# A change to a kernel

A Trainium2 kernel in raw Bass. Each change is traced through the code before it is run; then its result is given, and at the end why.

## The inputs

From the reference program:

~~~python
D_MODEL = 1024
BATCH = 1
SEQ = 256
DEPTH = 2
MEM_LEN = 256
N_EVEN = (DEPTH + 1) // 2
N_ODD = DEPTH // 2
D_FF = 2816
NORM_EPS = 1e-6
ATTN_BLOCK = 128
RET_HEADS = 4
RET_DK = 128
RET_DV = 128
RET_CHUNK = 128
RET_ROPE_BASE = 10000.0
SSM_HEADS = 8
SSM_HEAD_DIM = 64
SSM_D_INNER = SSM_HEADS * SSM_HEAD_DIM
SSM_D_STATE = 64
SSM_GROUPS = 2
SSM_CONV = 4
SSM_CHUNK = 128
SSM_CONV_DIM = SSM_D_INNER + 2 * SSM_GROUPS * SSM_D_STATE
EVEN_SPLITS = (RET_HEADS * RET_DK, RET_HEADS * RET_DK, RET_HEADS * RET_DV, RET_HEADS * RET_DV, SSM_D_INNER, SSM_CONV_DIM, SSM_HEADS)
EVEN_IN = sum(EVEN_SPLITS)
EVEN_MIX = RET_HEADS * RET_DV + SSM_D_INNER
NSA_HEADS = 8
NSA_KV_HEADS = 2
NSA_HEAD_DIM = 64
NSA_CMP_BLOCK = 32
NSA_CMP_STRIDE = 16
NSA_CMP_HIDDEN = 256
NSA_SEL_BLOCK = 64
NSA_TOPN = 16
NSA_WINDOW = 512
NSA_SEL_QBLOCK = 64
NSA_FORCE_SCORE = 1e6
SWA_HEADS = 8
SWA_KV_HEADS = 2
SWA_HEAD_DIM = 64
SWA_WINDOW = 128
ODD_IN = sum(ODD_SPLITS)
XATTN_HEADS = 4
~~~

The reference program's inputs, by name, type and shape:

~~~text
x: float32 [1, 256, 1024]
mem: float32 [1, 256, 1024]
norm_w: float32 [2, 4, 1024]
final_norm_w: float32 [1024]
mem_norm_w: float32 [1024]
ffn_w_gate: float32 [2, 2, 1024, 2816]
ffn_w_up: float32 [2, 2, 1024, 2816]
ffn_w_down: float32 [2, 2, 2816, 1024]
xattn_wq: float32 [2, 1024, 1024]
xattn_wkv: float32 [2, 1024, 2048]
xattn_wo: float32 [2, 1024, 1024]
even_w_in: float32 [1, 1024, 3336]
even_w_out: float32 [1, 1024, 1024]
ssm_conv_w: float32 [1, 4, 768]
ssm_conv_b: float32 [1, 768]
ssm_dt_bias: float32 [1, 8]
ssm_a_log: float32 [1, 8]
ssm_d: float32 [1, 8]
ssm_norm_w: float32 [1, 512]
odd_w_in: float32 [1, 1024, 2072]
odd_w_out: float32 [1, 1024, 1024]
nsa_cmp_pe: float32 [1, 2, 32, 64]
nsa_cmp_w1: float32 [1, 2, 2048, 256]
nsa_cmp_w2: float32 [1, 2, 256, 64]
swa_sinks: float32 [1, 8]
~~~

## The kernel

This version passes the check below. Parts that the changes do not touch are left out, as marked.

~~~python
from contextlib import ExitStack
import numpy as np
import concourse.bass as bass
from concourse import mybir
F32 = mybir.dt.float32
F32R = mybir.dt.float32r
BF16 = mybir.dt.bfloat16
ALU = mybir.AluOpType
ACT = mybir.ActivationFunctionType
AX = mybir.AxisListType
P = 128
SEQ, MEM, D = 256, 256, 1024
TT = SEQ // P
KT = D // P
DFF = 2816
CW = 256
FJ = DFF // CW
CHUNK = KT * CW
EPS = 1e-6
RING = 3
# ... lines 21 to 29 left out
CMP_PAIRS = CMP_BLK // 2
# ... lines 31 to 45 left out
        at, w = CONSTS[name]
# ... lines 47 to 72 left out
        both = np.zeros((P, width))
# ... lines 74 to 92 left out
    at, n = {}, 0
# ... lines 94 to 98 left out
    for layer in range(2):
# ... lines 100 to 123 left out
def build(nc, d, out):
    at, n_chunks = chunk_plan()
    ctx = ExitStack()
    with ctx:
# ... lines 128 to 133 left out
        ps = ctx.enter_context(nc.psum_tensor("ps", [P, 8, 512], F32))
        x = sb("x", [P, TT, D])
        xn = sb("xn", [P, TT, D])
        hT = sb("hT", [P, KT, 2, SEQ], F32R)
        hT_hi, hT_lo = hT[:, :, 0, :], hT[:, :, 1, :]
# ... lines 139 to 143 left out
        w_hi = sb("w_hi", [P, RING, CHUNK], F32R)
        w_lo = sb("w_lo", [P, RING, CHUNK], F32R)
# ... lines 146 to 199 left out
        hi_done = sem("hi_done")
        lo_done = sem("lo_done")
        chunks_used = sem("chunks_used")
# ... lines 203 to 208 left out
        x_weighted, row_weighted, quarter_done, sums_added, scaled = (
            sem(n) for n in ("x_weighted", "row_weighted", "quarter_done", "sums_added", "scaled"))
        consts_made = sem("consts_made")
        small_w_set = sem("small_w_set")
        row_done = sem("row_done")
# ... lines 214 to 220 left out
        hT_done = sem("hT_done")
        x_added = sem("x_added")
# ... lines 223 to 227 left out
        cols_hi_done, half_done = sem("cols_hi_done"), sem("half_done")
# ... lines 229 to 237 left out
        oT_done = sem("oT_done")
        k_read, v_read = sem("k_read"), sem("v_read")
        act_step, dve_step, pool_step = sem("act_step"), sem("dve_step"), sem("pool_step")
        SETS = {("norm", 0, 1): 0, "mix0": 1, ("norm", 0, 2): 2, ("norm", 0, 3): 3, ("norm", 1, 0): 4,
# ... lines 242 to 247 stand in the diff
            return 1 + 4 * layer + i if layer or i else 0
        def keys(layer, i):
            return first_keys[:, :, :] if layer + i == 0 else xk[:, 2 * i:2 * i + 2, :]
        def sum_at(v, t):
# ... lines 252 to 254 left out
        def norm_col(v, k):
            c = (8 if v == 1 else nth(v)) * KT + k
# ... lines 257 to 259 left out
        def pieces_of(name):
# ... lines 261 to 281 left out
            src = d["xattn_wo"][layer] if kind == "wo" else d["even_w_out" if layer == 0 else "odd_w_out"][0]
            return [(("k", D), src[2 * P * i:2 * P * (i + 1), :].rearrange("(k p) c -> p k c", p=P))]
        order = sorted((v, k) for k, v in at.items() if k[0] != "ffn")
# ... lines 285 to 347 left out
        es = even_sems
# ... lines 349 to 391 left out
        KV_BANK = [(4, 3, 3, 5, 6, 5, 7, 4), (4, 4, 4, 3, 3, 3, 3, 4)]
        FILL = {("norm", 0, 1): (0, 0), ("norm", 0, 2): (0, 7), ("norm", 0, 3): (1, 0), ("norm", 1, 0): (1, 1), ("norm", 1, 1): (1, 2),
# ... lines 394 to 398 left out
        PV_AFTER = [1, 3, 4, 5]
        PV_BANK = [7, 7, 7, 0]
# ... lines 401 to 424 left out
        def _(sp):
# ... lines 426 to 435 left out
            def ffn(layer, which, first=False):
# ... lines 437 to 439 left out
                down = d["ffn_w_down"][layer, which].rearrange("(j k p) c -> j p k c", k=2, p=P)
                if first:
                    for q in range(4):
                        ks = slice(2 * q, 2 * q + 2)
# ... lines 444 to 446 left out
                    for kh in range(2):
                        ks = slice(4 * kh, 4 * kh + 4)
# ... lines 449 to 464 left out
                if first:
# ... lines 466 to 468 left out
                    sp.wait_ge(start_done, KT)
                    sp.dma_start(turned_raw, d["memT"][:, :, :]).then_inc(memT_in, 16)
                    tables = small_loads()
                    for j in range(2, 6):
                        turn(j)
                        for dst, src in tables[3 * (j - 2):3 * (j - 1)]:
                            sp.dma_start(dst, src).then_inc(small_in, 16)
                    for j, (a, b) in ((6, (0, 4)), (7, (4, 7))):
                        turn(j)
                        with nc.allow_non_contiguous_dma(reason="a few KB of per-channel columns"):
                            for dst, src in strided_loads()[a:b]:
                                sp.dma_start(dst, src).then_inc(small_in, 16)
# ... lines 481 to 491 left out
            for h in range(2):
                hs = slice(h * 512, (h + 1) * 512)
                sp.wait_ge(scaled, h + 1)
                sp.dma_start(out[0, 0:P, hs], xn[:, 0, hs]).then_inc(out_sent, 16)
            sp.wait_ge(xn_done, 1)
            sp.dma_start(out[0, P:2 * P, 512:], xn[:, 1, 512:]).then_inc(out_sent, 16)
            sp.wait_ge(out_sent, 2 * 16 * TT)
        @block.scalar
        def _(act):
# ... lines 501 to 505 left out
            def hi_upto(limit):
                for n in range(made[0], min(limit, n_chunks)):
                    act.wait_ge(raw_in[n % RING], landed(n))
                    if n >= RING:
                        act.wait_ge(chunks_used, n - RING + 1)
                    for hi, _, src in parts_of(n):
# ... lines 512 to 520 stand in the diff
                                             scale=D ** -0.5, accum_out=msum[:, sum_at(v, t) + h:sum_at(v, t) + h + 1])\
                          .then_inc(sq_done, 1)
            def evac_hi(w, dst, tiles=(0, 1)):
                for t in tiles:
                    for kh in range(2):
                        act.wait_ge(transposed, 4 * w + 2 * t + kh + 1)
# ... lines 527 to 538 stand in the diff
                    nc.scalar.activation(dst[:, k, :], turned_raw[:, k, :], ACT.Copy,
                                         scale=norm_col(v, k)).then_inc(done, 1)
            def hi_half(n, kh):
                cs = slice(kh * CHUNK // 2, (kh + 1) * CHUNK // 2)
                nc.scalar.activation(w_hi[:, n % RING, cs], raw[:, n % RING, cs], ACT.Copy)\
                  .then_inc(hi_done if kh else halves_hi, 1)
                made[0] = n + kh
            def start():
                act.wait_ge(norm_cols_in, 16)
                for q in range(4):
# ... lines 549 to 555 left out
                    nc.scalar.activation(w_hi[:, 0, cs], raw[:, 0, cs], ACT.Copy)\
                      .then_inc(quarters_hi if q < 3 else hi_done, 1)
                act.wait_ge(up_half_in, 16)
                hi_half(1, 0)
                act.wait_ge(raw_in[1], landed(1))
                hi_half(1, 1)
            def row_copy(v, bank):
# ... lines 563 to 574 stand in the diff
                if ("norm", layer, i) in FILL:
                    kv_chunk(*FILL["norm", layer, i])
            def kv_chunk(layer, i):
                if i >= 4:
                    act.wait_ge(chunks_used, at["kv", layer, i] + 1)
                    act.wait_ge(rstd_done, 4)
                    for t in range(TT):
                        ins = nc.scalar.activation(xv[:, t, (i - 4) * CW:(i - 3) * CW],
                                                   ps[:, KV_BANK[layer][i], t * CW:(t + 1) * CW], ACT.Copy,
# ... lines 584 to 586 left out
            def ffn(layer, which):
                f, base = 2 * layer + which, at["ffn", layer, which]
                def gate_out(j, used):
                    act.wait_ge(chunks_used, used)
                    if not isinstance(j, int) or j + f:
                        act.wait_ge(gate_read, j + f * FJ)
                    nc.scalar.activation(gate_lo, ps[:, 0:2, SEQ:], ACT.Copy).then_inc(gate_copied, 1)
# ... lines 594 to 598 left out
                def up_out(j, used):
                    act.wait_ge(chunks_used, used)
                    if not isinstance(j, int) or j + f:
                        act.wait_ge(up_read, j + f * FJ)
                    nc.scalar.activation(up_lo, ps[:, 2:4, SEQ:], ACT.Copy).then_inc(up_copied, 1)
                def hidden(count, dst):
                    act.wait_ge(mult_done, count)
                    nc.scalar.activation(dst, gu.rearrange("p (k c) -> p k c", k=2),
                                         ACT.Copy).then_inc(gu_hi_done, 1)
                def turn(j, between=lambda c: None):
                    def split(m):
                        act.wait_ge(raw_in[m % RING], (j - 1) * 16 + landed(m))
                        act.wait_ge(chunks_used, (j - 1) * 3 + (m - RING + 1))
                        nc.scalar.activation(w_hi[:, m % RING, :], raw[:, m % RING, :], ACT.Copy).then_inc(hi_done, 1)
# ... lines 613 to 619 left out
                    act.wait_ge(chunks_used, j * 3 + (base + 2))
# ... lines 621 to 862 left out
            def unit_exp(u, t):
# ... lines 864 to 867 left out
                for h in range(4):
                    if t == 0:
                        dst, src = od.p0[i][:, h, :], ps[:, 0, h * P:(h + 1) * P]
                    else:
                        dst, src = od.p1[i][:, h, :], ps[:, 1 + h % 2, (h // 2) * SEQ:(h // 2 + 1) * SEQ]
# ... lines 873 to 908 left out
            for i, (t, c0, n) in enumerate(spans):
                act.wait_ge(x_added, 4 * 7 + i + 1)
                sums = msum[:, sum_at(9, 0) + i:sum_at(9, 0) + i + 1] if i < 4 else msq[:, 8:9]
                nc.scalar.activation(squares_out.rearrange("p t h c -> p t (h c)")[:, t, c0:c0 + n], x[:, t, c0:c0 + n],
                                     ACT.Square, scale=D ** -0.5, accum_out=sums).then_inc(sq_done, 1)
            for i, (t, h) in enumerate(BLOCKS[:3]):
# ... lines 915 to 917 left out
                nc.scalar.activation(xn[:, t, hs], xn[:, t, hs], ACT.Copy, scale=rstd[:, t:t + 1]).then_inc(scaled, 1)
            act.wait_ge(scaled, 3)
            act.dma_start(out[0, P:2 * P, 0:512], xn[:, 1, 0:512]).then_inc(out_sent, 16)
        @block.vector
        def _(dve):
# ... lines 923 to 928 left out
            def lo_upto(limit):
                for n in range(made[0], min(limit, n_chunks)):
                    dve.wait_ge(hi_done, n + 1)
                    for hi, lo, src in parts_of(n):
                        ins = V.tensor_tensor(lo, src, hi.bitcast(F32), ALU.subtract)
                    ins.then_inc(lo_done, 1)
                    made[0] = n + 1
            def norm_rows():
                c0, lower, upper = sum_at(9, 0), slice(0, 512), slice(512, 1024)
                dve.wait_ge(x_added, 4 * 8)
                dve.wait_ge(chunks_used, n_chunks)
                xs = x[:, 1, 768:]
                V.scalar_tensor_tensor(xs, ps[:, 0, 0:256], half_rstd[:, 1:2], xs, ALU.mult, ALU.add).then_inc(x_added, 1)
                dve.wait_ge(norm_w_in, 16)
                V.tensor_tensor(xn[:, 1, lower], x[:, 1, lower], norm_w[:, lower], ALU.mult).then_inc(row_weighted, 1)
                dve.wait_ge(sq_done, 4 * 9 + 4)
                step(V.tensor_scalar(msq[:, 9:10], msum[:, c0 + 2:c0 + 3], msum[:, c0 + 3:c0 + 4], EPS, ALU.add, ALU.add))
                dve.wait_ge(sq_done, 4 * 9 + 5)
                V.tensor_tensor(msq[:, 1:2], msq[:, 8:9], msq[:, 9:10], ALU.add).then_inc(sums_added, 1)
                dve.wait_ge(x_added, 4 * 8 + 1)
# ... lines 949 to 961 stand in the diff
            def turned_lo(v, hi, lo, ks, hi_sem, done):
                for k in ks:
                    dve.wait_ge(hi_sem, k + 1)
                    V.scalar_tensor_tensor(lo[:, k, :], turned_raw[:, k, :], norm_col(v, k), hi[:, k, :].bitcast(F32),
                                           ALU.mult, ALU.subtract).then_inc(done, 1)
            def lo_half(n, kh):
                cs = slice(kh * CHUNK // 2, (kh + 1) * CHUNK // 2)
                if kh:
                    dve.wait_ge(hi_done, n + 1)
# ... lines 971 to 974 left out
                if kh:
                    ins.then_inc(lo_done, 1)
                made[0] = n + kh
            def start():
                for q in range(4):
# ... lines 980 to 983 left out
                    else:
                        dve.wait_ge(hi_done, 1)
                    V.tensor_tensor(w_lo[:, 0, cs], raw[:, 0, cs], w_hi[:, 0, cs].bitcast(F32), ALU.subtract)\
                     .then_inc(quarters_lo if q < 3 else lo_done, 1)
                lo_half(1, 0)
                lo_half(1, 1)
            def k_out(layer, i):
                dve.wait_ge(chunks_used, at["kv", layer, i] + 1)
# ... lines 992 to 995 left out
            def evac_lo(w, hi, lo, tiles=(0, 1)):
                for t in tiles:
                    for kh in range(2):
                        dve.wait_ge(hT_hi_done, 2 * t + kh + 1)
                        ks, ts = slice(4 * kh, 4 * kh + 4), slice(t * P, (t + 1) * P)
                        V.tensor_tensor(lo[:, ks, ts], ps[:, 2 * t + kh, :].rearrange("p (k c) -> p k c", c=P),
                                        hi[:, ks, ts].bitcast(F32), ALU.subtract).then_inc(hT_done, 1)
            def oT_lo(count, k0, bank):
                dve.wait_ge(oT_hi_done, count)
                V.tensor_tensor(hT_lo[:, k0:k0 + 2, :], ps[:, bank, :].rearrange("p (a c) -> p a c", a=2),
                                hT_hi[:, k0:k0 + 2, :].bitcast(F32), ALU.subtract).then_inc(oT_done, 1)
# ... lines 1007 to 1027 stand in the diff
                    dve.wait_ge(gate_copied, j + (f * FJ + 1))
                    V.tensor_tensor(gate, gate_lo, ps[:, 0:2, 0:SEQ], ALU.add).then_inc(gate_read, 1)
                def gate_scale(j):
                    dve.wait_ge(gate_read, j + (f * FJ + 1))
                    V.tensor_tensor(gate, gate, rstd_row.unsqueeze(1).to_broadcast([P, 2, SEQ]),
                                    ALU.mult).then_inc(gate_scaled, 1)
                def up_sum(j):
                    dve.wait_ge(up_copied, j + (f * FJ + 1))
                    V.tensor_tensor(up, up_lo, ps[:, 2:4, 0:SEQ], ALU.add).then_inc(up_read, 1)
# ... lines 1037 to 1046 left out
                def turn(j, between=lambda c: None):
                    def split(m):
                        dve.wait_ge(hi_done, (j - 1) * 3 + (m + 1))
                        V.tensor_tensor(w_lo[:, m % RING, :], raw[:, m % RING, :],
                                        w_hi[:, m % RING, :].bitcast(F32), ALU.subtract).then_inc(lo_done, 1)
# ... lines 1052 to 1280 left out
            def odd():
                def read(name, b):
# ... lines 1283 to 1285 left out
                    if name[0] == "q":
                        dst = od.qn if name[1] == "n" else od.qs
# ... lines 1288 to 1295 left out
                    else:
                        j = "swa".index(name)
                        for g in range(2):
                            for par in range(2):
                                gs, at_ = slice(64 * g, 64 * g + 64), slice(64 * par, 64 * par + 64)
# ... lines 1301 to 1324 left out
                for t in range(TT):
                    for par in range(2):
                        src = ps[:, 4, t * 128:(t + 1) * 128].rearrange("p (m n) -> p m n", m=4)
# ... lines 1328 to 1372 left out
            def maxima(u):
                a, g = UNITS[u]
                for t in range(TT):
# ... lines 1376 to 1379 left out
                    if t == 0:
                        src = ps[:, 0, :].rearrange("p (h c) -> p h c", h=4)
                    else:
                        src = ps[:, 1:3, :].rearrange("p b (m c) -> p b m c", m=2)
# ... lines 1384 to 1446 left out
        def _(pool):
# ... lines 1448 to 1456 left out
            def norm(v):
                dst = rstd_mem if v == 1 else rstd
# ... lines 1459 to 1468 left out
            def last_norm():
# ... lines 1470 to 1474 left out
                c0 = sum_at(9, 0)
# ... lines 1476 to 1480 left out
            def even():
# ... lines 1482 to 1485 left out
                for i in range(4):
                    pool.wait_ge(es["rot_read"], i + 1)
                    a, b, c, e = ev.rot
                    dst = ev.q_rot if i < 2 else ev.k_rot
# ... lines 1490 to 1512 left out
                    G.tensor_scalar(ev.ld[:, t, h, :], const("after"),
                                    ev.dta[:, 8 * t + h:8 * t + h + 1], None, ALU.mult).then_inc(es["ld_done"], 1)
# ... lines 1515 to 1522 left out
            for v in range(3, 9):
# ... lines 1524 to 1526 left out
                if v == norm_no(1, 1):
                    pool.wait_ge(hT_done, 4 * SETS["norm", 1, 1] + 4)
# ... lines 1529 to 1533 left out
        def _(pe):
            mm = nc.tensor.matmul
            def product3(dst, l_hi, l_lo, r_hi, r_lo, start, stop):
                mm(dst, l_hi, r_hi, start=start, stop=False)
                mm(dst, l_hi, r_lo, start=False, stop=False)
                return mm(dst, l_lo, r_hi, start=False, stop=stop)
            def cols(w, n, k, width, lo, hi):
                return w[:, n % RING, k * width + lo:k * width + hi]
            def to_features(n, dst, a_hi, a_lo, tiles=(0, 1), col0=0, ks=range(KT)):
                for m in tiles:
                    lo, hi = col0 + m * P, col0 + (m + 1) * P
                    for k in ks:
                        last = product3(dst[:, m * SEQ:(m + 1) * SEQ],
                                        cols(w_hi, n, k, CW, lo, hi), cols(w_lo, n, k, CW, lo, hi),
                                        a_hi[:, k, :], a_lo[:, k, :], k == 0, k == KT - 1)
                return last
            def wide_hi(n, bank0, tiles=(0, 1), ks=range(KT)):
                for m in tiles:
# ... lines 1552 to 1563 stand in the diff
                        last = mm(ps[:, bank0 + m, SEQ:], cols(w_lo, n, k, CW, m * P, (m + 1) * P), hT[:, k, 0, :],
                                  start=False, stop=k == KT - 1)
                return last
            def to_tokens(n, dst, width, a_hi, a_lo, col0=0, tiles=(0, 1), ks=range(KT)):
                for t in tiles:
                    ts = slice(t * P, (t + 1) * P)
                    for k in ks:
                        last = product3(dst[:, t * width:(t + 1) * width], a_hi[:, k, ts], a_lo[:, k, ts],
# ... lines 1572 to 1622 stand in the diff
                        pe.wait_ge(memT_done, KT)
# ... lines 1624 to 1634 stand in the diff
                              start=True, stop=True)
                return last
            def rstd_rows(v, bank):
                pe.wait_ge(rstd_done, 2 * v + 2)
                rows_of(rstd, bank).then_inc(row_mm, 1)
            def small_features(w0, width):
                for k in range(KT):
                    c0 = 2 * (w0 + k * width)
                    last = mm(ps[:, 3, :], small_parts[:, c0:c0 + P], hT[:, k, :, :].rearrange("p a c -> p (a c)"),
                              start=k == 0, stop=k == KT - 1)
                return last
            def small_tokens(src, width, both):
                for t in range(TT):
                    for i in range(2):
                        c0 = i * SEQ + t * P
                        last = mm(ps[:, 3, t * width:(t + 1) * width], src[0:2 * width, c0:c0 + P],
                                  both[0:2 * width, :], start=i == 0, stop=i == 1)
# ... lines 1652 to 1658 stand in the diff
                v = norm_no(layer, 3 * which)
                w = SETS.get(("norm", layer, 3 * which))
                if f == 0:
                    for q in range(4):
                        ks = range(2 * q, 2 * q + 2)
# ... lines 1664 to 1666 left out
                        else:
                            pe.wait_ge(hi_done, 1)
                        wide_hi(0, 0, ks=ks)
                        if q < 3:
                            pe.wait_ge(quarters_lo, q + 1)
                        else:
                            pe.wait_ge(lo_done, 1)
                        last = wide_lo(0, 0, ks=ks)
                    used(last)
                    pe.wait_ge(halves_hi, 1)
                    wide_hi(1, 2, ks=range(4))
                    pe.wait_ge(hi_done, 2)
# ... lines 1679 to 1696 stand in the diff
                    used(wide_lo(base + 1, 2))
                    rstd_rows(v, 5)
                def turn(j, first):
                    n = base + 2
                    pe.wait_ge(gate_read, j + f * FJ)
                    pe.wait_ge(hi_done, j * 3 + (n + 1 - 3))
                    wide_hi(n, 0)
                    pe.wait_ge(lo_done, j * 3 + (n + 1 - 3))
                    used(wide_lo(n, 0))
                    if first and f == 0:
                        rstd_rows(0, 5)
                    pe.wait_ge(up_read, j + f * FJ)
                    pe.wait_ge(hi_done, j * 3 + (n + 2 - 3))
                    wide_hi(n + 1, 2)
                    pe.wait_ge(lo_done, j * 3 + (n + 2 - 3))
                    used(wide_lo(n + 1, 2))
                    pe.wait_ge(lo_done, j * 3 + (n + 3 - 3))
# ... lines 1714 to 1720 left out
                pe.wait_ge(lo_done, n + 1)
                if f < 3:
                    key = ("norm", layer + which, 1 - which)
                    hidden_down((f + 1) * FJ, n, False, True, turn_ahead(norm_no(key[1], key[2]), key))
                else:
                    hidden_down((f + 1) * FJ, n, False, True)
            def kv_half(layer, i, half, ks=range(KT)):
                n, bank = at["kv", layer, i], ps[:, KV_BANK[layer][i], :]
                pe.wait_ge(lo_done, n + 1)
                before = [m for m in range(i) if KV_BANK[layer][m] == KV_BANK[layer][i]]
                if before:
                    pe.wait_ge(*kv_out(layer, before[-1]))
                if i < 4:
                    return to_features(n, bank, memT_hi, memT_lo, tiles=(half,), ks=ks)
                return to_tokens(n, bank, CW, memT_hi, memT_lo, tiles=(half,), ks=ks)
# ... lines 1736 to 1748 stand in the diff
                def project(i):
                    pe.wait_ge(lo_done, wq + i + 1)
                    if i == 3:
                        pe.wait_ge(xs_["q_read"], u + 1)
                    used(to_features(wq + i, ps[:, i % 3, :], hT_hi, hT_lo))
# ... lines 1754 to 1763 left out
                def turned(h):
# ... lines 1765 to 1768 left out
                    bank = (3, 1, 2, 3)[h]
# ... lines 1770 to 1782 left out
                pe.wait_ge(hT_done, 4 * SETS["norm", layer, 2] + 4)
# ... lines 1784 to 1791 left out
                scores(3)
                for h in range(XH):
                    turned(h)
                    if h:
# ... lines 1796 to 1803 stand in the diff
                    n = E + e
                    pe.wait_ge(lo_done, n + 1)
                    if bank_free:
                        pe.wait_ge(es[bank_free[0]], bank_free[1])
                    if e < 3:
                        used(to_features(n, ps[:, e % 3, :], hT_hi, hT_lo))
                    else:
                        used(to_tokens(n, ps[:, e % 3, :], CW, hT_hi, hT_lo))
                pe.wait_ge(hT_done, 4 * SETS["norm", 0, 1] + 4)
# ... lines 1813 to 1899 left out
                for t, bank in enumerate((7, 1)):
                    pe.wait_ge(es["s_done"], t + 1)
                    for h in range(RET_H):
                        last = mm(ps[:, bank, h * P:(h + 1) * P], ev.s[:, t, h, :], ev.v[:, t, h * P:(h + 1) * P],
# ... lines 1904 to 1908 left out
                for h in range(RET_H):
                    last = mm(ps[:, 4, h * P:(h + 1) * P], ev.qT[:, 1, h, :], ev.kv[:, h, :], start=True, stop=True)
                last.then_inc(es["o_mm"], 1)
                pe.wait_ge(es["y_ready"], 2)
# ... lines 1913 to 1919 stand in the diff
                pe.wait_ge(*kv_out(0, 5))
                out_chunks(at["mixout", 0, 0], last_bank=lambda: pe.wait_ge(*kv_out(0, 6)),
                           between=turn_ahead(3, ("norm", 0, 2)))
            def odd():
                def project(name, bank):
                    n = at["odd", name]
                    pe.wait_ge(lo_done, n + 1)
                    if name[0] == "q":
                        last = to_features(n, bank, hT_hi, hT_lo)
# ... lines 1929 to 1940 left out
                pe.wait_ge(hT_done, 4 * SETS["norm", 1, 1] + 4)
                small_features(GATE_AT, 3 * NH).then_inc(os_["gate_mm"], 1)
                for c, name in enumerate(ODD_ORDER):
# ... lines 1944 to 1951 left out
                    if c == 3:
                        pe.wait_ge(os_["read"], 3)
                        pe.wait_ge(*kv_out(1, 2))
                        for kv in range(2):
                            for g in range(2):
                                for t in range(TT):
                                    for par in range(2):
                                        c0 = (2 * kv + g) * P + t * 64
# ... lines 1960 to 1966 left out
                def compress(i):
# ... lines 1968 to 1970 left out
                    for k in range(8):
                        pair = 8 * half + k
                        c0 = (kv * CMP_PAIRS + pair) * 64
# ... lines 1974 to 2004 left out
                for t in range(TT):
                    for m in range(4):
                        c0 = 128 * t + 32 * m
# ... lines 2008 to 2019 left out
                for u in range(6):
                    i, half = UNIT_FILL[u]
                    if u < 5:
                        scores(u + 1)
                        ks = range(KT)
                    else:
                        kv_half(1, i, half, range(3))
                        ks = range(3, KT)
# ... lines 2028 to 2044 left out
                out_chunks(at["mixout", 1, 0], lambda i: pe.wait_ge(oT_done, OT_BASE["odd"] + i + 1),
                           between=turn_ahead(7, ("norm", 1, 2)))
            def scores(u):
# ... lines 2048 to 2054 left out
                def head(e, t, last=False):
# ... lines 2056 to 2059 left out
                    c0 = (e // 2) * SEQ
# ... lines 2061 to 2081 left out
            def turned(u):
# ... lines 2083 to 2088 left out
                for b in range(3):
                    pe.wait_ge(os_["p_done"], 2 * u + min(b, 1) + 1)
                    for h in range(4):
                        src = od.p0[i][:, h, :] if b == 0 else od.p1[i][:, h, (b - 1) * P:b * P]
                        last = nc.tensor.transpose(ps[:, 4 + b, h * P:(h + 1) * P], src, ident)
                    last.then_inc(os_["p_T"], 1)
            def values(r):
                u, bank = PV_AFTER[r], PV_BANK[r]
# ... lines 2097 to 2164 left out
~~~

## The check

Each version is built for the chip and then run in the instruction-level simulator with its race detector on. The run must end, and the outputs must be finite and agree with the reference within bounds. A version can fail by a data race, a semaphore race, a deadlock, NaN or inf, wrong values, a read of memory that it has not written, or a refusal by the build. The simulator fills memory that was never written with NaN and refuses most reads of bytes that still belong to an earlier tile.

## Change 1, to the kernel above

~~~diff
--- before.py
+++ after.py
@@ -242,6 +242,13 @@
                 ("norm", 1, 1): 5, ("norm", 1, 2): 6, ("norm", 1, 3): 7}
         HALF_DONE = {0: 2, 4: 4, 5: 6, 6: 8, 8: 10}
         BLOCKS = [(0, 0), (0, 1), (1, 0), (1, 1)]
+        TURN_ORDER = {("norm", 1, 3): [(0, 0), (1, 0), (0, 1), (1, 1)]}
+        def turn_order(key):
+            return TURN_ORDER[key] if key in TURN_ORDER else BLOCKS
+        TURN_BANKS = {(0, 0): (2, 3), (1, 0): (0, 1), (0, 1): (4, 6), (1, 1): (5, 2)}
+        def turned_at(t, kh, k, key):
+            bank, c = (TURN_BANKS[t, kh][k // 2], k % 2) if key in TURN_ORDER else (2 * t + kh, k)
+            return ps[:, bank, c * P:(c + 1) * P]
         def nth(v):
             return v - 1 if v else 0
         def norm_no(layer, i):
@@ -512,9 +519,9 @@
                         ins = nc.scalar.activation(hi, src, ACT.Copy)
                     ins.then_inc(hi_done, 1)
                     made[0] = n + 1
-            def squares(v, src, ready, tiles=(0, 1)):
+            def squares(v, src, ready, tiles=(0, 1), halves=(0, 1)):
                 for t in tiles:
-                    for h in range(2):
+                    for h in halves:
                         ready(t, h)
                         squared = squares_out[:, t, h, :] if v < 2 or v == 9 else xn[:, t, h * 512:(h + 1) * 512]
                         nc.scalar.activation(squared, src[:, t, h * 512:(h + 1) * 512], ACT.Square,
@@ -527,12 +534,12 @@
                         nc.scalar.activation(dst[:, 4 * kh:4 * kh + 4, t * P:(t + 1) * P],
                                              ps[:, 2 * t + kh, :].rearrange("p (k c) -> p k c", c=P),
                                              ACT.Copy).then_inc(hT_hi_done, 1)
-            def weighted_hi(v, w, blocks):
+            def weighted_hi(v, key, blocks):
                 for t, kh in blocks:
-                    act.wait_ge(transposed, 4 * w + 2 * t + kh + 1)
+                    act.wait_ge(transposed, 4 * SETS[key] + turn_order(key).index((t, kh)) + 1)
                     for k in range(4):
                         nc.scalar.activation(hT_hi[:, 4 * kh + k, t * P:(t + 1) * P],
-                                             ps[:, 2 * t + kh, k * P:(k + 1) * P], ACT.Copy,
+                                             turned_at(t, kh, k, key), ACT.Copy,
                                              scale=norm_col(v, 4 * kh + k)).then_inc(cols_hi_done, 1)
             def turned_hi(v, dst, ks, done):
                 for k in ks:
@@ -563,12 +570,20 @@
                 act.wait_ge(row_mm, nth(v) + 1)
                 nc.scalar.activation(rstd_row, ps[:, bank, 0:SEQ], ACT.Copy).then_inc(row_read, 1)
             def norm(layer, i):
-                v = norm_no(layer, i)
+                v, key = norm_no(layer, i), ("norm", layer, i)
+                order = turn_order(key)
                 def added(t, h):
-                    act.wait_ge(x_added, 4 * (v - 2) + 2 * t + h + 1)
-                for t in range(TT):
-                    weighted_hi(v, SETS["norm", layer, i], BLOCKS[2 * t:2 * t + 2])
-                    squares(v, x, added, tiles=(t,))
+                    act.wait_ge(x_added, 4 * (v - 2) + order.index((t, h)) + 1)
+                if key in TURN_ORDER:
+                    weighted_hi(v, key, order[:1])
+                    squares(v, x, added, tiles=(0,), halves=(0,))
+                    weighted_hi(v, key, order[1:])
+                    squares(v, x, added, tiles=(0,), halves=(1,))
+                    squares(v, x, added, tiles=(1,))
+                else:
+                    for t in range(TT):
+                        weighted_hi(v, key, order[2 * t:2 * t + 2])
+                        squares(v, x, added, tiles=(t,))
                 if v == 2:
                     act.wait_ge(mem_row_mm, 1)
                     nc.scalar.activation(mem_row[:, :], ps[:, 5, 0:MEM], ACT.Copy).then_inc(mem_row_done, 1)
@@ -949,13 +964,16 @@
                 dve.wait_ge(rstd_done, 2 * 9 + 2)
                 V.scalar_tensor_tensor(xn[:, 1, upper], x[:, 1, upper], rstd[:, 1:2], norm_w[:, upper],
                                        ALU.mult, ALU.mult).then_inc(xn_done, 1)
-            def weighted_lo(v, w, blocks):
+            def weighted_lo(v, key, blocks):
                 for t, kh in blocks:
-                    b = 2 * t + kh
-                    dve.wait_ge(cols_hi_done, 16 * (nth(v) - 1) + 4 * b + 4)
+                    at_ = turn_order(key).index((t, kh))
+                    if key not in TURN_ORDER:
+                        dve.wait_ge(cols_hi_done, 16 * (nth(v) - 1) + 4 * at_ + 4)
                     for k in range(4):
+                        if key in TURN_ORDER and k % 2 == 0:
+                            dve.wait_ge(cols_hi_done, 16 * (nth(v) - 1) + 4 * at_ + k + 2)
                         ks, ts = 4 * kh + k, slice(t * P, (t + 1) * P)
-                        ins = V.scalar_tensor_tensor(hT_lo[:, ks, ts], ps[:, b, k * P:(k + 1) * P],
+                        ins = V.scalar_tensor_tensor(hT_lo[:, ks, ts], turned_at(t, kh, k, key),
                                                      norm_col(v, ks), hT_hi[:, ks, ts].bitcast(F32),
                                                      ALU.mult, ALU.subtract)
                     ins.then_inc(hT_done, 1)
@@ -1007,21 +1025,23 @@
             def add_residual(last_chunk, coef, norm=None):
                 r[0] += 1
                 lo_upto(last_chunk + 2)
-                for t in range(TT):
-                    for h in range(2):
-                        if t == 0 or h == 0:
-                            dve.wait_ge(row_done, 3 * (r[0] - 1) + 2 * t + h + 1)
-                        elif last_chunk == n_chunks - 1:
-                            dve.wait_ge(quarter_done, 1)
-                        else:
-                            dve.wait_ge(chunks_used, last_chunk + 1)
-                        xs = x[:, t, h * 512:(h + 1) * 512]
-                        by = coef if isinstance(coef, float) else coef[:, t:t + 1]
-                        V.scalar_tensor_tensor(xs, ps[:, 4 + 2 * t + h, :], by, xs,
-                                               ALU.mult, ALU.add).then_inc(x_added, 1)
-                        if norm and (t, h) in ((0, 1), (1, 1)):
-                            weighted_lo(norm_no(norm[1], norm[2]), SETS[norm],
-                                        [(0, 0)] if t == 0 else [(0, 1), (1, 0), (1, 1)])
+                order = turn_order(norm)
+                for i, (t, h) in enumerate(order):
+                    if i < 3:
+                        dve.wait_ge(row_done, 3 * (r[0] - 1) + i + 1)
+                    elif last_chunk == n_chunks - 1:
+                        dve.wait_ge(quarter_done, 1)
+                    else:
+                        dve.wait_ge(chunks_used, last_chunk + 1)
+                    xs = x[:, t, h * 512:(h + 1) * 512]
+                    by = coef if isinstance(coef, float) else coef[:, t:t + 1]
+                    V.scalar_tensor_tensor(xs, ps[:, 4 + 2 * t + h, :], by, xs,
+                                           ALU.mult, ALU.add).then_inc(x_added, 1)
+                    if norm in TURN_ORDER:
+                        if i:
+                            weighted_lo(norm_no(norm[1], norm[2]), norm, order[i - 1:i] if i < 3 else order[2:])
+                    elif norm and i in (1, 3):
+                        weighted_lo(norm_no(norm[1], norm[2]), norm, order[:1] if i == 1 else order[1:])
             def ffn(layer, which):
                 f, base = 2 * layer + which, at["ffn", layer, which]
                 def gate_sum(j):
@@ -1552,12 +1572,6 @@
                     for k in ks:
                         mm(ps[:, bank0 + m, :], cols(w_hi, n, k, CW, m * P, (m + 1) * P),
                            hT[:, k, :, :].rearrange("p a c -> p (a c)"), start=k == 0, stop=False)
-            def wide_hi_rows(n, bank0, t):
-                ts = slice(t * P, (t + 1) * P)
-                for m in range(2):
-                    for k in range(KT):
-                        mm(ps[:, bank0 + m, :].rearrange("p (a c) -> p a c", a=2)[:, :, ts],
-                           cols(w_hi, n, k, CW, m * P, (m + 1) * P), hT[:, k, :, ts], start=t + k == 0, stop=False)
             def wide_lo(n, bank0, ks=range(KT)):
                 for m in range(2):
                     for k in ks:
@@ -1572,51 +1586,64 @@
                                         cols(w_hi, n, k, CW, col0, col0 + width),
                                         cols(w_lo, n, k, CW, col0, col0 + width), k == 0, k == KT - 1)
                 return last
-            def down(n, a_hi, a_lo, first, final, last_bank=None, between=lambda t, h: None):
-                for t in range(TT):
+            def down(n, a_hi, a_lo, first, final, last_bank=None, between=lambda i: None, order=BLOCKS):
+                for i, (t, h) in enumerate(order):
                     ts = slice(t * P, (t + 1) * P)
-                    for h in range(2):
-                        if last_bank and t and h:
-                            last_bank()
-                        if n == n_chunks - 1 and t and h:
-                            for dst, c0 in ((ps[:, 7, 0:256], 512), (ps[:, 0, 0:256], 768)):
-                                for k in range(2):
-                                    last = product3(dst, a_hi[:, k, ts], a_lo[:, k, ts],
-                                                    cols(w_hi, n, k, D, c0, c0 + 256), cols(w_lo, n, k, D, c0, c0 + 256),
-                                                    c0 == 768 and k == 0, k == 1)
-                                if c0 == 512:
-                                    last.then_inc(quarter_done, 1)
-                            continue
-                        for k in range(2):
-                            last = product3(ps[:, 4 + 2 * t + h, :], a_hi[:, k, ts], a_lo[:, k, ts],
-                                            cols(w_hi, n, k, D, h * 512, (h + 1) * 512),
-                                            cols(w_lo, n, k, D, h * 512, (h + 1) * 512),
-                                            first and k == 0, final and k == 1)
-                        if final and 2 * t + h < 3:
-                            last.then_inc(row_done, 1)
-                            between(t, h)
+                    if last_bank and t and h:
+                        last_bank()
+                    if n == n_chunks - 1 and t and h:
+                        for dst, c0 in ((ps[:, 7, 0:256], 512), (ps[:, 0, 0:256], 768)):
+                            for k in range(2):
+                                last = product3(dst, a_hi[:, k, ts], a_lo[:, k, ts],
+                                                cols(w_hi, n, k, D, c0, c0 + 256), cols(w_lo, n, k, D, c0, c0 + 256),
+                                                c0 == 768 and k == 0, k == 1)
+                            if c0 == 512:
+                                last.then_inc(quarter_done, 1)
+                        continue
+                    for k in range(2):
+                        last = product3(ps[:, 4 + 2 * t + h, :], a_hi[:, k, ts], a_lo[:, k, ts],
+                                        cols(w_hi, n, k, D, h * 512, (h + 1) * 512),
+                                        cols(w_lo, n, k, D, h * 512, (h + 1) * 512),
+                                        first and k == 0, final and k == 1)
+                    if final and i < 3:
+                        last.then_inc(row_done, 1)
+                        between(i)
                 return last
             def used(ins):
                 return ins.then_inc(chunks_used, 1)
-            def transposes(w, ready, src=xn, blocks=BLOCKS):
+            def transposes(ready, src=xn, blocks=BLOCKS, key=None):
                 for t, kh in blocks:
                     ready(t, kh)
                     for k in range(4):
                         c = (4 * kh + k) * P
-                        last = nc.tensor.transpose(ps[:, 2 * t + kh, k * P:(k + 1) * P],
+                        last = nc.tensor.transpose(turned_at(t, kh, k, key),
                                                    src[:, t, c:c + P], ident)
                     last.then_inc(transposed, 1)
-            def x_ready(v):
-                return lambda t, kh: pe.wait_ge(x_added, 4 * (v - 2) + 2 * t + kh + 1)
+            def x_ready(v, key):
+                return lambda t, kh: pe.wait_ge(x_added, 4 * (v - 2) + turn_order(key).index((t, kh)) + 1)
             def turn_ahead(v, key):
-                def between(t, h):
-                    if 2 * t + h:
-                        transposes(SETS[key], x_ready(v), x, [(0, 2 * t + h - 1)])
+                def between(i):
+                    if i:
+                        transposes(x_ready(v, key), x, turn_order(key)[i - 1:i], key)
                 return between
+            def first_turned(v, key, n):
+                order, w = turn_order(key), SETS[key]
+                low, high = range(4), range(4, KT)
+                transposes(x_ready(v, key), x, order[2:3], key)
+                pe.wait_ge(hi_done, n + 1)
+                pe.wait_ge(hT_done, 4 * w + 2)
+                wide_hi(n, 0, tiles=(0,), ks=low)
+                transposes(x_ready(v, key), x, order[3:], key)
+                wide_hi(n, 0, tiles=(1,), ks=low)
+                pe.wait_ge(lo_done, n + 1)
+                wide_lo(n, 0, ks=low)
+                pe.wait_ge(hT_done, 4 * w + 4)
+                wide_hi(n, 0, ks=high)
+                used(wide_lo(n, 0, ks=high))
             def norm(v, key):
                 if key in FILL:
                     layer, i = FILL[key]
-                    transposes(SETS[key], x_ready(v), x, [(1, 0)])
+                    transposes(x_ready(v, key), x, [(1, 0)])
                     if v == 2:
                         pe.wait_ge(rstd_done, 4)
                         rows_of(rstd_mem, 5).then_inc(mem_row_mm, 1)
@@ -1624,11 +1651,11 @@
                     kv_half(layer, i, 0, range(4))
                     if v == 7:
                         pe.wait_ge(v_read, 7)
-                    transposes(SETS[key], x_ready(v), x, [(1, 1)])
+                    transposes(x_ready(v, key), x, [(1, 1)])
                     kv_half(layer, i, 0, range(4, KT))
                     used(kv_half(layer, i, 1))
                 else:
-                    transposes(SETS[key], x_ready(v), x, [(1, 0), (1, 1)])
+                    first_turned(v, key, at["ffn", key[1], 1])
             def rows_of(cols_, bank):
                 for t in range(TT):
                     last = mm(ps[:, bank, t * P:(t + 1) * P], cols_[:, t:t + 1].to_broadcast([P, P]), ident,
@@ -1652,7 +1679,7 @@
                 return last
             def ffn(layer, which):
                 f, base = 2 * layer + which, at["ffn", layer, which]
-                def hidden_down(j, n, first, final, between=lambda t, h: None):
+                def hidden_down(j, n, first, final, between=lambda i: None):
                     pe.wait_ge(gu_done, j)
                     used(down(n, gu_hi_last if final else gu_hi, gu_lo_last if final else gu_lo, first, final,
                               between=between))
@@ -1679,18 +1706,13 @@
                     wide_hi(1, 2, ks=range(4, KT))
                     pe.wait_ge(lo_done, 2)
                     used(wide_lo(1, 2))
-                elif f == 3:
-                    pe.wait_ge(hi_done, base + 1)
-                    for t in range(TT):
-                        pe.wait_ge(hT_done, 4 * w + 2 * t + 2)
-                        wide_hi_rows(base, 0, t)
-                else:
+                elif ("norm", layer, 3 * which) in FILL:
                     pe.wait_ge(hT_done, 4 * w + 4)
                     pe.wait_ge(hi_done, base + 1)
                     wide_hi(base, 0)
-                if f:
                     pe.wait_ge(lo_done, base + 1)
                     used(wide_lo(base, 0))
+                if f:
                     pe.wait_ge(hi_done, base + 2)
                     wide_hi(base + 1, 2)
                     pe.wait_ge(lo_done, base + 2)
@@ -1736,13 +1758,14 @@
             def kv_chunk(layer, i):
                 kv_half(layer, i, 0)
                 used(kv_half(layer, i, 1))
-            def out_chunks(first_n, waits=None, last_bank=None, between=lambda t, h: None):
+            def out_chunks(first_n, waits=None, last_bank=None, between=lambda i: None, order=BLOCKS):
                 for i in range(4):
                     if waits:
                         waits(i)
                     pe.wait_ge(lo_done, first_n + i + 1)
                     used(down(first_n + i, hT_hi[:, 2 * i:2 * i + 2, :], hT_lo[:, 2 * i:2 * i + 2, :],
-                              i == 0, i == 3, last_bank if i == 0 else None, between))
+                              i == 0, i == 3, last_bank if i == 0 else None, between,
+                              order if i == 3 else BLOCKS))
             def cross(layer):
                 u = 4 * layer
                 wq, wo = at["wq", layer, 0], at["wo", layer, 0]
@@ -1796,8 +1819,9 @@
                         values(h - 1)
                 values(XH - 1)
                 b = OT_BASE[f"cross{layer}"]
+                key = ("norm", layer, 3)
                 out_chunks(wo, lambda i: pe.wait_ge(oT_done, b + i + 1),
-                           between=turn_ahead(norm_no(layer, 3), ("norm", layer, 3)))
+                           between=turn_ahead(norm_no(layer, 3), key), order=turn_order(key))
             def even():
                 E = at["even", "x0"]
                 def project(e, bank_free=None):
@@ -1913,7 +1937,7 @@
                 for i in range(3, 6):
                     kv_chunk(0, i)
                 pe.wait_ge(*kv_out(0, 2))
-                transposes(SETS["mix0"], lambda t, kh: pe.wait_ge(es["mix_done"], t + 1))
+                transposes(lambda t, kh: pe.wait_ge(es["mix_done"], t + 1))
                 kv_chunk(0, 6)
                 pe.wait_ge(hT_done, 4 * SETS["mix0"] + 4)
                 pe.wait_ge(*kv_out(0, 3))
~~~

### Trace

1. Hunks in order.
- `TURN_ORDER`, `TURN_BANKS`, `turned_at`: for key ("norm",1,3), order (0,0),(1,0),(0,1),(1,1); each block's transposes go to two banks, columns 0:256: (2,3), (0,1), (4,6), (5,2).
- ACT `squares` gains `halves`; `weighted_hi` waits on `transposed` by order index and reads `turned_at`.
- ACT `norm`: new interleave, `x_added` by order index.
- DVE `weighted_lo`: waits on `cols_hi_done` per pair of k; reads `turned_at`.
- DVE `add_residual`: follows the order, `row_done` by index i.
- PE `wide_hi_rows` removed; `down` takes `order`; `transposes` writes `turned_at`; `first_turned` added (banks 0, 1, 4, 5, 6, 2; `hT_done`, `hi_done`, `lo_done`, `chunks_used`).
- PE `ffn`: the `f == 3` branch removed, the first chunk moved under `in FILL`.
- `out_chunks` passes `order` for i == 3; `cross` passes it; `mix0` call loses an argument.

2. Constants. `norm_no(1,3)` = 1+4+3 = 8, so v = 8, nth = 7, w = `SETS` 7. `transposed` base 28, `hT_done` base 28, `cols_hi_done` base 16·6 = 96, `x_added` base 4·6 = 24; the later `act.wait_ge(x_added, 4 * 7 + i + 1)` starts at 29, which agrees. Order indices: B0=(0,0), B1=(1,0), B2=(0,1), B3=(1,1). Accumulators `ps[:, 4+2t+h]`: B0 bank 4, B1 bank 6, B2 bank 5, B3 bank 7.

3. Other keys. For `BLOCKS` the index equals 2t+kh and `turned_at` gives bank 2t+kh, column k·128. `i < 3` equals the old `t == 0 or h == 0`; `order[:1]`, `order[1:]` equal the old lists; `turn_order(None)` returns `BLOCKS`. Could a key other than (1,3) reach `first_turned`? The printed part of `FILL` holds (0,1), (0,2), (0,3), (1,0), (1,1); its rest is left out. In `ffn`, f=1 uses (0,3) and f=2 uses (1,0), both in `FILL`, so they keep their branch. The removed `f == 3` branch and the comment-free `else` point to (1,3) as the only user; membership of (1,2) is in the unprinted lines.

4. PE sequence in the last wo chunk. B0 matmuls, `row_done` +1; `between(0)` does nothing. B1, `row_done` +2; `between(1)` waits `x_added` 25 and transposes B0 into banks 2, 3. B2, `row_done` +3; `between(2)` waits 26, transposes B1 into banks 0, 1. B3 matmuls, `chunks_used`. Then `first_turned`: wait 27, B2 into banks 4, 6; waits `hi_done`, `hT_done` 30; `wide_hi` bank 0; wait 28, B3 into banks 5, 2.

5. Were banks 0–3 free for B0 and B1? Before the change banks 0 and 1 were written at these two points and banks 2, 3 later, so banks 2, 3 are now written earlier. `cross` uses bank 3 in `turned` (`(3, 1, 2, 3)[h]`). Chunk i=3 starts after `pe.wait_ge(oT_done, b + 4)`; `oT_lo` increments it after waiting `oT_hi_done` and reading its bank. The probability tiles read from `turned` banks feed `values`, each of which precedes the oT of its own head, so those reads lie upstream of `oT_done` at b + 4. The lines of those readers are left out.

6. B2 into banks 4, 6. Their last readers are DVE adds B0, B1 (`x_added` 25, 26). PE has itself waited for 25, 26 and now 27, and each add increments on completion. Closed by `x_ready`.

7. B3 into banks 5, 2. Bank 5 was read by add B2 (27); PE waited 28. Bank 2 holds B0's k=0,1, read by ACT and DVE. `pe.wait_ge(hT_done, 4 * w + 2)` = 30 covers `weighted_lo` of B0 and B1, whose increments sit on the last instruction; the Trainium skill, "PSUM — Partial Sum Buffer", states the VectorE queue is strict FIFO. DVE waited `cols_hi_done` 98 and 100 before those, so ACT's reads are done too.

8. `wide_hi(n, 0, …, ks=low)` overwrites banks 0, 1, which held B1. The same wait on 30 frees them. It reads `hT` k 0..3 for all 256 tokens, hi and lo: B0 gives tokens 0:128, B1 tokens 128:256, both kh=0. All written by 30. The high half reads k 4..7 after `hT_done` 32.

9. ACT against DVE on one bank. ACT reads k=0,1 from the first bank, k=2,3 from the second. DVE k=0 waits 96+4·at+2 and reads the first bank while ACT reads the second; k=2 waits +4. While DVE finishes a block, ACT reads the next: B0 (2,3) against B1 (0,1); B1 against B2 (4,6); B2 against B3 (5,2). Could ACT read bank 2 for B3 while DVE reads it for B0? B3's transposes follow `hT_done` 30, and ACT waits `transposed` 32. ACT's bank 4, 6 reads follow `transposed` 31, after add 27; its bank 5 read follows add 28. DVE's add of bank 7 meets no other engine: PE writes 4, 6, 0 then.

10. PE against readers. PE writes banks 0, 1 while ACT and DVE read 4, 6, 5, 2: disjoint. The B3 transposes write 5, 2 while B2 is read from 4, 6. After `first_turned`, `wide_hi(base + 1, 2)` writes banks 2, 3 and `rstd_rows(v, 5)` bank 5; both follow `hT_done` 32 on PE's queue, which covers B3's reads. The first down matmuls into 4–7 come later still.

11. Accumulation. Bank 0 gets `start` at k=0 for m=0, bank 1 at k=0 for m=1, each writing all 512 columns; `wide_lo` low has `start=False`, `stop` only at k=7. The B3 transposes clear bits only in banks 5, 2, since the zero region is one bank, so the open groups in 0, 1 survive. The order hi, lo, hi, lo with `ks` matches the form of the `f == 0` quarters, with one start per bank.

12. Deadlock. DVE runs add B0, add B1, lo B0, add B2, lo B1, add B3, lo B2, lo B3. Add B1 needs `row_done` +2, given before PE waits 25. lo B0 needs ACT, which needs `transposed` 29, after 25. Add B2 needs `row_done` +3, given after B0's transposes. lo B1 needs 30, after 26; ACT's `squares` between waits only 25. Add B3 needs `chunks_used`, issued before `first_turned`. PE's wait on `hT_done` 30 needs lo B1, free of later PE work. `lo_upto(last_chunk + 2)` makes chunk last+1 before the adds; with n the chunk after wo, `lo_done` n+1 and `hi_done` n+1 are supplied as in the removed branch, which held the same three waits. No cycle.

13. Counts and sums. ACT squares (0,0), (0,1), (1,0), (1,1) with waits 25, 27, 26, 28: `sq_done` keeps its old order, so Pool's `norm` sees the same meaning; `sum_at(v, t) + h` is unchanged. Four increments each of `transposed`, `hT_done`, `x_added`, three of `row_done`, sixteen of `cols_hi_done`, one `used` for chunk base. Each semaphore has one incrementing engine in this stretch. Squares write `xn` and read `x`; DVE writes other blocks of `x` meanwhile.

14. Legality. Transposes of fp32 `x` to 128-column PSUM slices; the DVE op keeps one PSUM input. No new allocation.

15. Weighing. No fault was found. The riskiest access is the B3 transpose into bank 2 and `wide_hi` into bank 0 shortly after their readers, closed by `pe.wait_ge(hT_done, 4 * w + 2)`; the remaining doubt is the earlier write of banks 2, 3 behind `oT_done`. The version is expected to pass.

Verdict before the run: it passes the check (chance of passing: 85 in 100).

### Result

The version passed the check. It also gave the right result on a Trainium2 chip.

## Why change 1 passed

A near version failed with a data race:

~~~text
PsumBankConflict: PSUM bank conflict (core 0): DVE READ(ps) and the earlier Activation READ(ps) both use PSUM bank 0, partitions 0-31, and nothing orders them: the earlier instruction is Activation instruction #642 and engine DVE is only synchronized with Activation instructions through #639.
Prior Instruction I-1590 : ACT Activation out=[dt.float32r@hT_set+1536:[[4096, 128], [1, 128]]] in=[dt.float32@ps_set+384:[[4096, 128], [1, 128]], 0, dt.float32@norm_cols_set+59:[[72, 128], [1, 1]], 0] func=ActivationFunctionType.Copy  update:S[cols_hi_done]++1
[cut]
~~~

From that version to this one (the hunks that bear on the fault; one other is left out):

~~~diff
--- before.py
+++ after.py
@@ -246,4 +246,8 @@
         def turn_order(key):
             return TURN_ORDER[key] if key in TURN_ORDER else BLOCKS
+        TURN_BANKS = {(0, 0): (2, 3), (1, 0): (0, 1), (0, 1): (4, 6), (1, 1): (5, 2)}
+        def turned_at(t, kh, k, key):
+            bank, c = (TURN_BANKS[t, kh][k // 2], k % 2) if key in TURN_ORDER else (2 * t + kh, k)
+            return ps[:, bank, c * P:(c + 1) * P]
         def nth(v):
             return v - 1 if v else 0
@@ -536,5 +540,5 @@
                     for k in range(4):
                         nc.scalar.activation(hT_hi[:, 4 * kh + k, t * P:(t + 1) * P],
-                                             ps[:, turn_order(key).index((t, kh)), k * P:(k + 1) * P], ACT.Copy,
+                                             turned_at(t, kh, k, key), ACT.Copy,
                                              scale=norm_col(v, 4 * kh + k)).then_inc(cols_hi_done, 1)
             def turned_hi(v, dst, ks, done):
@@ -967,8 +971,8 @@
                         dve.wait_ge(cols_hi_done, 16 * (nth(v) - 1) + 4 * at_ + 4)
                     for k in range(4):
-                        if key in TURN_ORDER:
-                            dve.wait_ge(cols_hi_done, 16 * (nth(v) - 1) + 4 * at_ + k + 1)
+                        if key in TURN_ORDER and k % 2 == 0:
+                            dve.wait_ge(cols_hi_done, 16 * (nth(v) - 1) + 4 * at_ + k + 2)
                         ks, ts = 4 * kh + k, slice(t * P, (t + 1) * P)
-                        ins = V.scalar_tensor_tensor(hT_lo[:, ks, ts], ps[:, at_, k * P:(k + 1) * P],
+                        ins = V.scalar_tensor_tensor(hT_lo[:, ks, ts], turned_at(t, kh, k, key),
                                                      norm_col(v, ks), hT_hi[:, ks, ts].bitcast(F32),
                                                      ALU.mult, ALU.subtract)
@@ -1608,10 +1612,10 @@
             def used(ins):
                 return ins.then_inc(chunks_used, 1)
-            def transposes(ready, src=xn, blocks=BLOCKS, order=BLOCKS):
+            def transposes(ready, src=xn, blocks=BLOCKS, key=None):
                 for t, kh in blocks:
                     ready(t, kh)
                     for k in range(4):
                         c = (4 * kh + k) * P
-                        last = nc.tensor.transpose(ps[:, order.index((t, kh)), k * P:(k + 1) * P],
+                        last = nc.tensor.transpose(turned_at(t, kh, k, key),
                                                    src[:, t, c:c + P], ident)
                     last.then_inc(transposed, 1)
~~~

The fragile place is the overlap of ScalarE's `weighted_hi` and VectorE's `weighted_lo` inside one block. The rule comes from the Trainium skill, "PSUM — Partial Sum Buffer": two engines on one bank × quadrant at once collide, reads against reads and disjoint columns included. The message applies the same rule.

The near version kept a block's four column groups in one bank and released VectorE per k, with `4 * at_ + k + 1`. The printed instruction is k=3 of block (0,0): `ps_set+384` = 3·128, `norm_cols_set+59` = 7·8+3, `hT_set+1536` = 3·512. VectorE was synchronized through #639, three before #642, which is k=0, `cols_hi_done` 97. The VectorE instruction is cut; it is likely the k=0 read of bank 0.

Here `TURN_BANKS[t, kh][k // 2]` puts k=0,1 in one bank and k=2,3 in another, and `dve.wait_ge(cols_hi_done, 16 * (nth(v) - 1) + 4 * at_ + k + 2)` admits VectorE to a bank only after both ScalarE reads of it: in block (0,0), 98 for bank 2 and 100 for bank 3. Consecutive blocks use disjoint pairs. Other keys keep one bank per block and are protected by the wait at `4 * at_ + 4`. Either half of the difference alone: not run.

The trace in hindsight. Step 9 decided it: ScalarE and VectorE are kept on different banks by the waits at 98 and 100. Step 15 ranked the accesses behind `hT_done` 30 as riskiest; the near version broke at step 9's place instead.

Step 12 is false in "the removed branch, which held the same three waits": that branch held `hi_done` and two `hT_done` waits (30, 32); the `lo_done` wait stood in the `if f:` block after it.

Step 11 is inexact in "the open groups in 0, 1 survive": at the B3 transposes only bank 0's group is open, since `wide_hi(n, 0, tiles=(1,), ks=low)` comes after them. Its conclusion stands.

Steps 3 (rest of `FILL`), 5 (earlier readers of banks 2, 3) and 12 (chunk after wo) rested on left-out lines. The pass settles these doubts for the check: no conflict on banks 2, 3 and no hang.

To carry over. When a wait between two engines that read the same PSUM data is made finer than a whole bank, check that the second engine enters a bank only after the first engine's last read of that bank; disjoint columns and read against read do not make it safe.
